# A change to a kernel

A Trainium2 kernel in Tile for eight cores. Each change is traced through the code before it is run; then its result is given, and at the end why.

## The inputs

From the reference program:

~~~python
D_MODEL = 2048
BATCH = 1
SEQ = 256
DEPTH = 1
ATT_HEAD_DIM = 128
ATT_HEADS = D_MODEL // ATT_HEAD_DIM
ATT_KV_HEADS = ATT_HEADS // 4
ATT_GROUP = ATT_HEADS // ATT_KV_HEADS
WINDOW = 128
BLOCK = 128
ROPE_THETA = 10000.0
RWKV_HEAD_DIM = 64
RWKV_HEADS = D_MODEL // RWKV_HEAD_DIM
RWKV_DIM = RWKV_HEADS * RWKV_HEAD_DIM
DECAY_LORA = max(32, int(round(1.8 * D_MODEL ** 0.5 / 32)) * 32)
ICLR_LORA = max(32, int(round(1.8 * D_MODEL ** 0.5 / 32)) * 32)
GATE_LORA = max(32, int(round(0.6 * D_MODEL ** 0.8 / 32)) * 32)
D_FF = 4 * D_MODEL
NORM_EPS = 1e-6
GN_EPS = 64e-5
MASK_VALUE = -1e30
Q_COLS = ATT_HEADS * ATT_HEAD_DIM
KV_COLS = ATT_KV_HEADS * ATT_HEAD_DIM
SHIFT_SIZES = [RWKV_DIM, RWKV_DIM, RWKV_DIM, DECAY_LORA, DECAY_LORA, ICLR_LORA, ICLR_LORA, GATE_LORA]
SHIFT_COLS = sum(SHIFT_SIZES)
IN_SIZES = [Q_COLS, KV_COLS, KV_COLS, SHIFT_COLS, D_MODEL, D_MODEL]
IN_COLS = sum(IN_SIZES)
kernel_name = 'hybrid_swa_rwkv7_sandwich_block'
def setup_float32(seed: int = 0) -> dict:
    key = jax.random.key(0)
    ks = jax.random.split(key, 26)
    f32 = jnp.float32
    nrm = lambda k, shape, scale: scale * jax.random.normal(k, shape, f32)
    gain = lambda k: 1.0 + 0.05 * jax.random.normal(k, (DEPTH, D_MODEL), f32)
    return {
        'x': jax.random.normal(ks[0], (BATCH, SEQ, D_MODEL), f32),
        'norm_pre_mix': gain(ks[1]),
        'w_in': nrm(ks[2], (DEPTH, D_MODEL, IN_COLS), D_MODEL ** -0.5),
        'mu_shift': jax.random.uniform(ks[3], (DEPTH, SHIFT_COLS), f32),
        'attn_sink': nrm(ks[4], (DEPTH, ATT_HEADS), 0.5),
        'w0_fwd': jax.random.uniform(ks[5], (DEPTH, RWKV_DIM), f32, -4.0, 0.5),
        'w_up_fwd': nrm(ks[6], (DEPTH, DECAY_LORA, RWKV_DIM), 0.1),
        'w0_bwd': jax.random.uniform(ks[7], (DEPTH, RWKV_DIM), f32, -4.0, 0.5),
        'w_up_bwd': nrm(ks[8], (DEPTH, DECAY_LORA, RWKV_DIM), 0.1),
        'a0_fwd': nrm(ks[9], (DEPTH, RWKV_DIM), 0.1),
        'a_up_fwd': nrm(ks[10], (DEPTH, ICLR_LORA, RWKV_DIM), 0.1),
        'a0_bwd': nrm(ks[11], (DEPTH, RWKV_DIM), 0.1),
        'a_up_bwd': nrm(ks[12], (DEPTH, ICLR_LORA, RWKV_DIM), 0.1),
        'g_up': nrm(ks[13], (DEPTH, GATE_LORA, RWKV_DIM), GATE_LORA ** -0.5),
        'k_k': 0.85 + nrm(ks[14], (DEPTH, RWKV_DIM), 0.05),
        'k_a': 1.0 + nrm(ks[15], (DEPTH, RWKV_DIM), 0.05),
        'r_k': nrm(ks[16], (DEPTH, RWKV_DIM), 0.1),
        'ln_x_gain': gain(ks[17]),
        'ln_x_bias': nrm(ks[18], (DEPTH, RWKV_DIM), 0.01),
        'w_out': nrm(ks[19], (DEPTH, D_MODEL, D_MODEL), D_MODEL ** -0.5),
        'norm_post_mix': gain(ks[20]),
        'norm_pre_ffn': gain(ks[21]),
        'w_ffn_up': nrm(ks[22], (DEPTH, D_MODEL, D_FF), D_MODEL ** -0.5),
        'w_ffn_down': nrm(ks[23], (DEPTH, D_FF, D_MODEL), D_FF ** -0.5),
        'norm_post_ffn': gain(ks[24]),
    }
def setup_float32(seed=0):
    import zlib
    import numpy as np
    out = dict(_drawn_inputs(seed))
    spreads = {}
    factors = {'attn_sink': 8.0, 'a0_fwd': 2.713, 'a0_bwd': 2.847, 'k_k': 3.049, 'ln_x_bias': 8.0}
    for name, (base, spread) in spreads.items():
        noise = np.random.default_rng([zlib.crc32(name.encode()), seed]).standard_normal(out[name].shape)
        drawn = base * np.exp(spread * noise) if base else spread * noise
        out[name] = __import__('jax').numpy.asarray(drawn.astype(out[name].dtype))
    for name, factor in factors.items():
        out[name] = (out[name] * factor).astype(out[name].dtype)
    return out
def setup_inputs():
    return {k: jnp.asarray(v).astype(jnp.bfloat16) for k, v in setup_float32(0).items()}
~~~

## The kernel

This version passes the check below. Parts that the changes do not touch are left out, as marked.

~~~python
import itertools
import math
import ml_dtypes
import numpy as np
import concourse.bass as bass
import concourse.tile as tile
from concourse import mybir
ALL = ("core_a", "core_b", "hbm")
BF = mybir.dt.bfloat16
F32 = mybir.dt.float32
AF = mybir.ActivationFunctionType
OP = mybir.AluOpType
# ... lines 13 to 17 left out
GN_EPS = 64e-5
# ... lines 19 to 30 left out
def _consts():
# ... lines 32 to 65 left out
    hsel = np.zeros((128, 2))
# ... lines 67 to 83 left out
def kernel(tc: tile.TileContext, ins: dict, outs: list) -> None:
    nc = tc.nc
    V, A, G, PE, SP = nc.vector, nc.scalar, nc.gpsimd, nc.tensor, nc.sync
# ... lines 87 to 91 left out
    with tc.tile_pool(name="sb", bufs=1) as sb, \
            tc.tile_pool(name="ps", bufs=1, space=bass.MemoryType.PSUM) as psp:
# ... lines 94 to 122 left out
        def S(shape, dt=BF, name=None):
            tag, bufs = share.get(name, (name, 1))
            return sb.tile(shape, dt, name=name, tag=tag, bufs=bufs)
# ... lines 126 to 128 left out
        pid = SP.partition_id()
        xin = S([128, 2, D], BF, "xin")
        xap = ins["x"][:, :, :].rearrange("o (b p) d -> p (o b) d", p=128)
        for b in range(2):
            SP.dma_start(out=xin[:, b, :], in_=xap[:, b, :])
        cps = [S([128, c_.shape[1]], BF, f"cp{i}") for i, c_ in enumerate(cdata)]
        voff = {}
        def rows(eng, stage, rw, base, names):
            for nm, key, n in names:
                eng.dma_start(out=stage[rw:rw + n, :], in_=ins[key][:, :].rearrange("o (r f) -> (o r) f", f=128))
                voff[nm] = base + rw
                rw += n
            return rw
        stA = S([16, 128], BF, "stageA")
        stM = S([7, 128], BF, "stageM")
# ... lines 144 to 149 stand in the diff
        p6 = pid % 6
        loff = 3072 + 6144 + p6 * 96 + (p6 // 5) * 32
        SP.dma_start(out=wl[:], in_=w2[:, :, bass.ds(loff, 128)])
        mu = ins["mu_shift"]
        voff["mul"], voff["mu"] = 16, 17
        SP.dma_start(out=stM[0:1, :], in_=mu[:, bass.ds(loff - 3072, 128)])
        SP.dma_start(out=stM[1:7, :], in_=mu[0, 0:6144].rearrange("(i c) -> i c", i=3)[:, bass.ds(pid * 256, 256)]
                     .rearrange("i (r f) -> i r f", f=128))
        wr = [S([128, 16, 256], BF, f"wr{i}") for i in range(3)]
        def wload(dst, off, n=2):
            st_ = 16 // n
            for h in range(n):
                SP.dma_start(out=dst[:, st_ * h:st_ * h + st_, :], in_=w2[:, st_ * h:st_ * h + st_, bass.ds(off, dst.shape[2])])
        wload(wr[1], 3072 + 2048 + pid * 256)
        SP.dma_start(out=cps[1][:], in_=cdram[1][:, :])
        wup = {}
        for d, sfx in enumerate(("fwd", "bwd")):
            for q in ("w", "a"):
# ... lines 168 to 177 stand in the diff
            return cps[i][:, o:o + n]
        EN = {mybir.EngineType.PE, mybir.EngineType.Activation, mybir.EngineType.DVE, mybir.EngineType.Pool}
        with tc.manual_schedule(engines=EN):
            vec = S([128, NV], F32, "vec")
            def vload(st_, n, base):
                vp = PB("ax", BF)
                PE.transpose(vp[:, 0:n], st_[0:n, :], K("ident")[0:n, 0:n])
                V.tensor_copy(vec[:, base:base + n], vp[:, 0:n])
            def vc(nm, i=0):
                return vec[:, voff[nm] + i:voff[nm] + i + 1]
            mhalf = S([128, 32], F32, "mhalf")
            G.memset(mhalf[:], -0.5)
            pads = {}
            for nm, n_ in (("l", 1), ("k", 2), ("r", 2)):
                pads[nm] = S([128, n_, 258], BF, f"pad{nm}" if n_ == 2 else "lpad")
                G.memset(pads[nm][:, :, 0:1], 0.0)
                G.memset(pads[nm][:, :, 257:258], 0.0)
            xsa, xsb, xms, xr = (S([128, 2], F32, n_) for n_ in ("xsa", "xsb", "xms", "xr"))
            xsq = S([128, 2, D], BF, "xsq")
            dg = [S([128, 128], BF, f"dg{b}") for b in range(2)]
            for b in range(2):
                A.activation(xsq[:, b, 1024:D], xin[:, b, 1024:D], AF.Square, accum_out=xsa[:, b:b + 1])
                V.tensor_tensor_reduce(xsq[:, b, 0:1024], xin[:, b, 0:1024], xin[:, b, 0:1024], 1.0, D * EPS, OP.mult, OP.add,
# ... lines 201 to 223 stand in the diff
            def proj_gen(dst, wt, n0, step=4):
                for kt in range(16):
                    PE.matmul(dst, wt[:, kt, n0:n0 + 128], xnT[:, kt, :], start=(kt == 0), stop=(kt == 15))
                    if kt % step == step - 1:
                        yield
# ... lines 229 to 238 stand in the diff
                eng.tensor_tensor(st, cpad[:, :, 0:256], cpad[:, :, 2:258], OP.add)
                yield
                for i in range(n):
                    V.scalar_tensor_tensor(out[:, i, :], st[:, i, :], hmu[:, mu0 + i:mu0 + i + 1], c1t[:, i, :],
                                           OP.mult, OP.add)
            def hn_stats(sq, sel):
                ps = PB("rw")
                for i in range(4):
                    PE.matmul(ps[:, 2 * i:2 * i + 2], sq[:, i * 128:i * 128 + 128], sel, start=True, stop=True)
                return ps
# ... lines 249 to 264 stand in the diff
                return t_[:].rearrange("p a t -> p (a t)")
            def c8(t_):
                return t_[:].rearrange("p a (c s) -> p (a c) s", s=C)
            def u3(ps):
                return ps[:].rearrange("p (u s) -> p u s", s=64)
            def bc(k, sl=slice(0, 64)):
                return K(k)[:, sl].unsqueeze(1).broadcast_to([128, 8, 64])
            def mm8(ps, *terms, order=None):
                for u in range(8):
                    o = order[u] if order else u
                    for h in range(2):
                        q = slice(64 * h, 64 * h + 64)
                        for i, (l_, r_) in enumerate(terms):
                            PE.matmul(ps[q, o * 64:o * 64 + 64], l_[q, u, :], r_[q, u, :], start=(i == 0),
                                      stop=(i == len(terms) - 1))
            def T8(nm):
                return S([128, 8, 64], BF, nm)
            rkv = {}
            for nm in "krv":
                rkv[nm] = S([128, 2, 256], BF, f"{nm}T")
            kT, rT, vT = rkv["k"], rkv["r"], rkv["v"]
            def rkv_gen(i):
                nm = "rkv"[i]
                if nm == "v":
                    pads[nm] = S([128, 2, 258], BF, f"pad{nm}")
                    G.memset(pads[nm][:, :, 0:1], 0.0)
# ... lines 291 to 302 stand in the diff
            V.tensor_scalar(omu[:], vec[:, voff["mul"]:voff["mul"] + 7], -1.0, 1.0, OP.mult, OP.add)
            hmu = S([128, 7], F32, "hmu")
            V.tensor_scalar(hmu[:], vec[:, voff["mul"]:voff["mul"] + 7], 0.5, None, OP.mult)
            lall = S([128, 8, 256], BF, "lall")
            kraw = S([128, 2, 256], BF, "kraw")
            ksq = S([128, 2, 256], BF, "ksq")
            gk = rkv_gen(1)
            thw = S([96, 2, 256], BF, "thw")
            def adv(g, n):
                for _ in range(n):
                    next(g)
            with tc.collective(replica_groups=GROUPS, shared_outs=[lall[:]], sems=1) as cc:
                lp = PB("pp")
                run(proj_gen(lp[:, 0:256], wl, 0))
# ... lines 317 to 323 stand in the diff
                def gated_dma(**kw):
                    d_ = SP.dma_start(**kw)
                    tc.add_manual_dep(d_.ins, gate_ins.ins.name, SYNC, reason="weights queue behind the LoRA exchange")
                def wload2(dst, off, n=2):
                    st_ = 16 // n
                    for h in range(n):
                        gated_dma(out=dst[:, st_ * h:st_ * h + st_, :], in_=w2[:, st_ * h:st_ * h + st_, bass.ds(off, dst.shape[2])])
# ... lines 331 to 341 left out
                gup = S([128, 2, 256], BF, "gup")
                gated_dma(out=gup[:], in_=ins["g_up"][:, :, :].rearrange("o (kt p) n -> p (o kt) n", p=128))
                wg = [S([128, 16, 256], BF, f"wg{i}") for i in range(2)]
                for i in range(2):
# ... lines 346 to 352 stand in the diff
                c2 = S([128, 2], F32, "c2")
                V.tensor_scalar(c2[:], vec[:, voff["ka"]:voff["ka"] + 2], 0.5, None, OP.mult)
                c1 = S([128, 2], F32, "c1")
                V.tensor_scalar(c1[:], vec[:, voff["ka"]:voff["ka"] + 2], -0.5, 1.0, OP.mult, OP.add)
                rkq = S([128, 2], F32, "rkq")
# ... lines 358 to 364 stand in the diff
            thz, tha, ld, L, e1, e2, e1x, e1i, e1l = ({} for _ in range(9))
            def low_rank(key, d, rhs):
                ps = PB("rw")
                for p in range(2):
                    PE.matmul(ps[:, p * 256:p * 256 + 256], wup[key, d][:, p * 128:p * 128 + 128], rhs,
                              start=True, stop=True)
                return ps
            def low_tanh(ps, d, bias0, tile_):
                for p in range(2):
                    A.activation(tile_[:, p, :], ps[:, p * 256:p * 256 + 256], AF.Tanh, scale=0.5,
                                 bias=hw0[:, bias0 + 2 * d + p:bias0 + 2 * d + p + 1])
            for d in range(2):
                thz[d] = S([128, 2, 256], F32, f"thz{d}")
                tha[d] = S([128, 2, 256], BF, f"tha{d}")
                ld[d] = S([128, 512], F32, f"ld{d}")
                e1[d] = S([128, 8, 66], BF, f"e1{d}")
                e2[d] = T8(f"e2{d}")
                L[d] = S([128, 513], F32, f"L{d}")
            G.memset(e1[0][:, :, 0:1], 1.0)
            G.memset(e1[1][:, :, 64:65], 1.0)
            G.memset(L[1][:, 0:1], 0.0)
            e1x[0], e1i[0], e1l[0] = e1[0][:, :, 0:64], e1[0][:, :, 1:65], e1[0][:, :, 64:65]
            e1x[1], e1i[1], e1l[1] = e1[1][:, :, 1:65], e1[1][:, :, 0:64], e1[1][:, :, 0:1]
# ... lines 388 to 434 stand in the diff
                G.tensor_tensor(KH[d][:], c8(kmod[d]), e2[d][:], OP.mult)
            RR, va = {}, S([128, 2, 128], BF, "va")
            def job_q():
                ps = PB("pp")
                for p in range(2):
                    yield from proj_gen(ps[:, p * 256:p * 256 + 256], wq, p * 128)
                A.activation(raw[:, 0:2, :], ps[:].rearrange("p (a t) -> p a t", a=2), AF.Copy)
                yield
            def job_k():
                ps = PB("pp")
                yield from proj_gen(ps[:, 0:256], wk, 0)
                A.activation(raw[:, 2, :], ps[:, 0:256], AF.Copy)
                yield
            def job_va():
                ps = PB("pp")
                yield from proj_gen(ps[:, 0:256], wv, 0)
                vr = S([128, 256], BF, "vraw")
                A.activation(vr[:], ps[:, 0:256], AF.Copy)
                yield
                tp = PB("pp", BF)
# ... lines 455 to 460 left out
            def job_gate(i):
                ps = PB("pp")
                for p in range(2):
                    yield from proj_gen(ps[:, p * 256:p * 256 + 256], wg[i], p * 128)
                A.activation(tg[i][:], ps[:], AF.Tanh, scale=0.5)
                yield
            qr = S([128, 3, 256], BF, "qkr")
            m1 = S([128, 512], BF, "m1")
            pT = S([128, 2, 2, 256], BF, "pT")
            def job_rope():
                qc = S([128, 3, 256], BF, "qkc")
                V.tensor_tensor(qc[:], raw[:], K("cos").unsqueeze(1).broadcast_to([128, 3, 256]), OP.mult)
                sw1 = PB("ax")
                PE.matmul(sw1[:], K("perm"), raw[:, 0:2, :].rearrange("p a t -> p (a t)"), start=True, stop=True)
                qs = S([128, 3, 256], BF, "qks")
                V.tensor_tensor(qs[:, 0:2, :], sw1[:].rearrange("p (a t) -> p a t", a=2),
                                K("sin").unsqueeze(1).broadcast_to([128, 2, 256]), OP.mult)
                yield
# ... lines 479 to 485 stand in the diff
                V.tensor_copy(sink32[:], sink[:])
                mx4, nm4, sm4, sk4, es4, den, rc, rch = (S([128, 4], F32, n_) for n_ in
                                                         ("mx4", "nm4", "sm4", "sk4", "es4", "den", "rc", "rch"))
                sc = S([128, 4, 256], F32, "sc")
                pr = S([128, 4, 256], BF, "pr")
                scale = 128 ** -0.5
                for h in range(2):
                    ps = PB("ax")
                    for b in range(2):
                        PE.matmul(ps[:, b * 256:b * 256 + 256], qr[:, h, b * 128:b * 128 + 128], qr[:, 2, :],
                                  start=True, stop=True)
                    for b in range(2):
                        i = 2 * h + b
                        V.tensor_tensor_reduce(sc[:, i, :], ps[:, b * 256:b * 256 + 256],
                                               K("amask")[:, b * 256:b * 256 + 256], scale, sink32[:, h:h + 1],
                                               OP.add, OP.max, mx4[:, i:i + 1])
                    c = slice(2 * h, 2 * h + 2)
                    V.tensor_scalar(nm4[:, c], mx4[:, c], -1.0, None, OP.mult)
                    V.tensor_tensor(sk4[:, c], nm4[:, c], sink32[:, h:h + 1].broadcast_to([128, 2]), OP.add)
                    yield
# ... lines 506 to 510 left out
                yield from job_bonus()
                V.tensor_tensor(den[:], sm4[:], es4[:], OP.add)
# ... lines 513 to 515 left out
                for i in range(4):
                    V.tensor_scalar(pn[:, i, :], pr[:, i, :], rch[:, i:i + 1], None, OP.mult)
                    if i % 2:
                        yield
                for h in range(2):
                    tp = PB("ax", BF)
                    for sblk in range(2):
                        for b in range(2):
                            PE.transpose(tp[:, sblk * 256 + b * 128:sblk * 256 + b * 128 + 128],
                                         pn[:, 2 * h + b, sblk * 128:sblk * 128 + 128], ident)
                    A.activation(pT[:, h], tp[:, 0:512].rearrange("p (a t) -> p a t", a=2), AF.Copy)
                    yield
            def job_pv():
                om = PB("ax")
                for h in range(2):
# ... lines 531 to 536 stand in the diff
            bv, gpc = S([128, 512], BF, "bv"), S([128, 512], BF, "gpc")
            def job_bonus():
                tgd = S([128, 2, 256], BF, "tgd")
                A.activation(tgd[:], lall[:, 4:6, :], AF.Tanh, scale=0.5)
                sgd = S([128, 2, 256], BF, "sgd")
                V.tensor_scalar(sgd[:], tgd[:], 0.5, 0.5, OP.mult, OP.add)
# ... lines 543 to 546 left out
                G.tensor_tensor(ks[:], kmod[0][:], kmod[1][:], OP.add)
                bq = S([128, 2, 256], BF, "bq")
                G.tensor_tensor(bq[:], ks[:], rr[:], OP.mult)
                gps = PB("ax")
                for p in range(2):
                    for kt in range(2):
                        PE.matmul(gps[:, p * 256:p * 256 + 256], gup[:, kt, p * 128:p * 128 + 128], sgd[:, kt, :],
                                  start=(kt == 0), stop=(kt == 1))
                A.activation(gpc[:], gps[:], AF.Copy)
                yield
# ... lines 557 to 561 left out
            def job_merge():
# ... lines 563 to 570 left out
                yield
            done = set()
            def jobs():
                yield from job_q()
                yield from job_k()
                done.add("qk")
                yield from job_va()
                done.add("va")
                yield from job_gate(1)
                done.add("g1")
                yield from job_gate(0)
                done.add("g0")
            def after(*need):
                while not done.issuperset(need):
                    yield
            def aux_jobs():
                yield from after("qk")
                yield from job_rope()
# ... lines 589 to 595 stand in the diff
                for _ in range(m):
                    next(as_, 0)
                for _ in range(n):
                    next(js, 0)
            lo, hi = slice(0, 64), slice(64, 128)
            st_, X2A, X1R, X2R, Z0, AS, KS, BS, DH, TK, TB = ({} for _ in range(11))
            def start(d):
                ps = PB("rw")
                mm8(ps, (BH[d], AA[d]))
                Q = T8(f"Q{d}_0")
                V.tensor_tensor(Q[:], u3(ps), bc(f"mb{d}", lo), OP.mult)
                ps = PB("rw")
                mm8(ps, (AA[d], BH[d]))
                P = T8(f"P{d}_0")
                V.tensor_tensor(P[:], u3(ps), bc(f"mp{d}"), OP.mult)
                st_[d] = [P, Q, None]
            def start_m(d):
                M = T8(f"M{d}_0")
                V.tensor_tensor(M[:], st_[d][1][:], bc("id64"), OP.add)
                st_[d][2] = M
            def level(d, lev):
                P, Q, M = st_[d]
                nP = nQ = None
                if lev <= 5:
                    ps = PB("rw")
                    mm8(ps, (Q, P))
                    nP = T8(f"P{d}_{lev}")
                    A.activation(nP[:], u3(ps), AF.Copy)
                if lev <= 4:
                    ps = PB("rw")
                    mm8(ps, (P, Q))
                    nQ = T8(f"Q{d}_{lev}")
                    if d == 0:
                        A.activation(nQ[:], u3(ps), AF.Copy)
                    else:
                        V.tensor_copy(nQ[:], u3(ps))
                if lev >= 2:
                    ps = PB("rw")
                    mm8(ps, (P, M))
                    nM = T8(f"M{d}_{lev}")
                    V.tensor_tensor(nM[:], u3(ps), M[:], OP.add)
                    M = nM
                st_[d] = [nP, nQ, M]
            alt = itertools.cycle(("ex", "yb"))
            def tr8(nm, src, scale=1.0, eng=A):
                tp = PB(next(alt), BF)
                for u in range(8):
                    for h in range(2):
                        q = slice(64 * h, 64 * h + 64)
                        PE.transpose(tp[q, u * 64:u * 64 + 64], src[q, u, :], ident[q, q])
                o = T8(nm)
                tv = tp[:, 0:512].rearrange("p (u s) -> p u s", s=C)
                if eng is A:
                    A.activation(o[:], tv, AF.Copy, scale=scale)
                else:
                    V.tensor_scalar(o[:], tv, scale, None, OP.mult)
                return o
            def masked(nm, lhsT, rhs, mask, pool):
                ps = PB(next(alt))
                mm8(ps, (lhsT, rhs))
                o = T8(nm)
                if pool:
                    rw_ = T8(nm + "w")
                    A.activation(rw_[:], u3(ps), AF.Copy)
                    G.tensor_tensor(o[:], rw_[:], mask, OP.mult)
                else:
                    V.tensor_tensor(o[:], u3(ps), mask, OP.mult)
                return o
            def tails(d):
                TK[d], TB[d] = T8(f"tk{d}"), T8(f"tb{d}")
                G.tensor_tensor(TB[d][:], BH[d][:], e1l[d].broadcast_to([128, 8, 64]), OP.mult)
                G.tensor_tensor(TK[d][:], KH[d][:], e1l[d].broadcast_to([128, 8, 64]), OP.mult)
                DH[d] = T8(f"dh{d}")
                G.tensor_tensor(DH[d][:], bc("id64"), e1l[d].broadcast_to([128, 8, 64]), OP.mult)
            def z0(d):
                ps = PB(next(alt))
                mm8(ps, (X2A[d], vS))
# ... lines 673 to 680 stand in the diff
                            L[1][:, 0:512].rearrange("p (c s) -> p c s", s=C), OP.subtract)
            A.activation(e1i[1], Lb[:], AF.Exp, scale=-0.5 * DEC)
# ... lines 683 to 723 stand in the diff
                    q = slice(64 * h, 64 * h + 64)
# ... lines 725 to 740 stand in the diff
                ps = PB("rw")
                mm8(ps, *terms, order=order)
                t_ = T8(nm)
                if add is not None:
                    V.tensor_tensor(t_[:], u3(ps), add[:], OP.add)
                elif eng is A:
                    A.activation(t_[:], u3(ps), AF.Copy)
                else:
# ... lines 749 to 768 stand in the diff
            fill(2)
            def g3(d, k):
                return GG[d][:].rearrange("p (a c) s -> p a c s", a=2)[:, :, k, :]
            def state(k, cur):
                sp_ = PB("rw")
                for d in range(2):
                    c = 3 - k if d else k
                    for p in range(2):
                        o = (2 * d + p) * 64
                        for h in range(2):
                            q = slice(64 * h, 64 * h + 64)
                            PE.matmul(sp_[q, o:o + 64], HT[d][q, 4 * p + c, :], cur[d][q, p, :], start=True, stop=True)
                nxt = {}
                for d in range(2):
                    sn = S([128, 2, 64], BF, f"S{d}_{k}")
                    V.tensor_tensor(sn[:], sp_[:, 128 * d:128 * d + 128].rearrange("p (c s) -> p c s", s=64), g3(d, k), OP.add)
# ... lines 785 to 787 left out
            cur.append(state(1, cur[1]))
            fill(2)
            yb = PB("yb")
            for d in range(2):
                for u in range(8):
                    for h in range(2):
                        q = slice(64 * h, 64 * h + 64)
                        PE.matmul(yb[q, u * 64:u * 64 + 64], U0[d][q, u, :], X1R[d][q, u, :], start=(d == 0 and u == 0),
                                  stop=False, skip_group_check=True)
            cur.append(state(2, cur[2]))
            fill(1)
            for d in range(2):
                for u in range(8):
                    for h in range(2):
                        q = slice(64 * h, 64 * h + 64)
                        PE.matmul(yb[q, u * 64:u * 64 + 64], vS[q, u, :], X2R[d][q, u, :], start=False, stop=False,
                                  skip_group_check=True)
            for k in range(1, 4):
                for d in range(2):
                    c = 3 - k if d else k
                    for p in range(2):
                        u = 4 * p + c
                        for h in range(2):
                            q = slice(64 * h, 64 * h + 64)
                            PE.matmul(yb[q, u * 64:u * 64 + 64], cur[k][d][q, p, :], RT[d][q, u, :], start=False,
# ... lines 813 to 829 stand in the diff
            V.tensor_tensor(flat(mg), yn[:], cst[:], OP.add)
        wuap = ins["w_ffn_up"][:, :, :].rearrange("o (kt p) n -> p (o kt) n", p=128)
        wu = [S([128, 4, 1024], BF, f"wu{h}") for h in range(4)]
        for h in range(4):
            SP.dma_start(out=wu[h][:], in_=wuap[:, 4 * h:4 * h + 4, :])
        wdap = ins["w_ffn_down"][:, :, :].rearrange("o (kt p) n -> p (o kt) n", p=128)
        wd = [S([128, 2, D], BF, f"wd{h}") for h in range(4)]
        for h in range(4):
            SP.dma_start(out=wd[h][:], in_=wdap[:, 2 * h:2 * h + 2, :])
        xq = S([128, 512], BF, "xq")
        SP.dma_start(out=xq[:], in_=ins["x"][:, :, :].rearrange("o t (q f) -> (o t q) f", f=512)[bass.ds(pid * 128, 128), :])
        gb = {}
        for nm in ("norm_post_mix", "norm_pre_ffn", "norm_post_ffn"):
            t_ = S([128, 512], BF, f"g_{nm}")
            SP.dma_start(out=t_[:], in_=ins[nm][0, :].rearrange("(q f) -> q f", f=512).partition_broadcast(32))
            gb[nm] = t_
        def rows_reduce(nm, lhs, rhs, nk, pool_tag):
# ... lines 847 to 851 left out
            with tc.collective(replica_groups=GROUPS, shared_outs=rcv, sems=4) as cc:
                incs = []
                for n in range(4):
# ... lines 855 to 862 left out
                    incs.append(cc.remote_dma_broadcast_einops(rcv[n], snd[n], remote_sem=cc.sems[n],
# ... lines 864 to 873 left out
        SP.dma_start(out=b4[:], in_=b4d[:, :])
# ... lines 875 to 899 left out
        with tc.collective(replica_groups=GROUPS, shared_outs=[h_ for h_ in halls], sems=2) as cc:
            incs = []
            for i in range(2):
# ... lines 903 to 912 left out
                incs.append(cc.remote_dma_broadcast_einops(halls[i], hnT[:], remote_sem=cc.sems[i],
# ... lines 914 to 941 left out
        with tc.collective(replica_groups=GROUPS, shared_outs=[o_ for o_ in oalls], sems=2) as cc:
            incs = []
            for i in range(2):
# ... lines 945 to 947 left out
                incs.append(cc.remote_dma_broadcast_einops(oalls[i], fo[:], remote_sem=cc.sems[i],
# ... lines 949 to 953 left out
~~~

## The check

Each version is built for the chip and then run in the instruction-level simulator with its race detector on. The run must end, and the outputs must be finite and agree with the reference within bounds. A version can fail by a data race, a semaphore race, a deadlock, NaN or inf, wrong values, a read of memory that it has not written, or a refusal by the build. The simulator fills memory that was never written with NaN and refuses most reads of bytes that still belong to an earlier tile. Tile gives a tile its slot at its first write; tiles of one tag take their slots in the order in which the code first writes them, while other ready work may be reordered; a deadlock over slots is found when the kernel is built.

## Change 1, to the kernel above

~~~diff
--- before.py
+++ after.py
@@ -144,6 +144,10 @@
         stB = S([18, 128], BF, "stageB")
         rows(A, stA, 0, 0, [("pre", "norm_pre_mix", 16)])
         A.dma_start(out=cps[0][:], in_=cdram[0][:, :])
+        rb = rows(G, stB, 0, 23, [("w00", "w0_fwd", 2), ("w01", "w0_bwd", 2), ("a00", "a0_fwd", 2), ("a01", "a0_bwd", 2)])
+        rb = rows(G, stB, rb, 23, [("kk", "k_k", 2), ("ka", "k_a", 2), ("rk", "r_k", 2), ("lng", "ln_x_gain", 2),
+                                    ("lnb", "ln_x_bias", 2)])
+        NV = 23 + rb
         pid = SP.partition_id()
         w2 = ins["w_in"][:, :, :].rearrange("o (kt p) n -> p (o kt) n", p=128)
         wl = S([128, 16, 128], BF, "wl")
@@ -168,10 +172,6 @@
                 t_ = S([96, 256], BF, f"{q}up{d}")
                 SP.dma_start(out=t_[:], in_=ins[f"{q}_up_{sfx}"][0, :, :])
                 wup[q, d] = t_
-        rb = rows(SP, stB, 0, 23, [("w00", "w0_fwd", 2), ("w01", "w0_bwd", 2), ("a00", "a0_fwd", 2), ("a01", "a0_bwd", 2)])
-        rb = rows(SP, stB, rb, 23, [("kk", "k_k", 2), ("ka", "k_a", 2), ("rk", "r_k", 2), ("lng", "ln_x_gain", 2),
-                                    ("lnb", "ln_x_bias", 2)])
-        NV = 23 + rb
         SP.dma_start(out=wr[0][:, 0:8, :], in_=w2[:, 0:8, bass.ds(3072 + pid * 256, 256)])
         def K(k):
             i, o, n = coff[k]
@@ -201,23 +201,26 @@
                                        xsb[:, b:b + 1])
                 V.tensor_scalar(xms[:, b:b + 1], xsa[:, b:b + 1], xsb[:, b:b + 1], 1.0 / D, OP.add, OP.mult)
                 G.tensor_tensor(xr[:, b:b + 1], xms[:, b:b + 1], mhalf[:, 0:1], OP.pow)
-                G.tensor_scalar(dg[b][:], K("ident"), xr[:, b:b + 1], None, OP.mult)
                 if b == 0:
                     vload(stA, 16, 0)
+                    A.activation(dg[0][:], K("ident"), AF.Copy, scale=xr[:, 0:1])
             xnT = S([128, 16, T], BF, "xnT")
             for b in range(2):
                 for g, tag in enumerate((("rw", "rw", "rw", "yb"), ("pp", "pp", "ex", "rw"))[b]):
                     tp = PB(tag)
+                    if b == 1 and g == 0:
+                        A.activation(dg[1][:], K("ident"), AF.Copy, scale=xr[:, 1:2])
                     for j in range(4):
                         kt = 4 * g + j
                         PE.matmul(tp[:, j * 128:j * 128 + 128], xin[:, b, kt * 128:kt * 128 + 128], dg[b][:],
                                   start=True, stop=True)
-                    if g % 2 == 0:
-                        V.tensor_tensor(xnT[:, 4 * g:4 * g + 4, b * 128:b * 128 + 128],
-                                        tp[:].rearrange("p (j t) -> p j t", j=4),
-                                        vec[:, 4 * g:4 * g + 4].unsqueeze(2).broadcast_to([128, 4, 128]), OP.mult)
-                    else:
-                        for j in range(4):
+                    n_ = 4 if g % 2 == 0 else (0, 2)[g == 3]
+                    if n_:
+                        V.tensor_tensor(xnT[:, 4 * g:4 * g + n_, b * 128:b * 128 + 128],
+                                        tp[:, 0:128 * n_].rearrange("p (j t) -> p j t", j=n_),
+                                        vec[:, 4 * g:4 * g + n_].unsqueeze(2).broadcast_to([128, n_, 128]), OP.mult)
+                    if g % 2:
+                        for j in range(n_, 4):
                             A.activation(xnT[:, 4 * g + j, b * 128:b * 128 + 128], tp[:, j * 128:j * 128 + 128], AF.Copy,
                                          scale=vc("pre", 4 * g + j))
             ident = K("ident")
@@ -229,10 +232,10 @@
             def run(gen):
                 for _ in gen:
                     pass
-            def shift(ps, cpad, c1t, st, out, mu0, n, eng):
+            def shift(ps, cpad, c1t, st, out, mu0, n, eng, ceng):
                 A.activation(cpad[:, :, 1:257], ps, AF.Copy)
                 for i in range(n):
-                    if n == 1:
+                    if ceng is V:
                         V.tensor_scalar(c1t[:, i, :], ps[:, i, :], omu[:, mu0 + i:mu0 + i + 1], None, OP.mult)
                     else:
                         A.activation(c1t[:, i, :], ps[:, i, :], AF.Copy, scale=omu[:, mu0 + i:mu0 + i + 1])
@@ -249,16 +252,13 @@
             def hn_rstd(ps, fin, nm):
                 s8 = S([128, 8], F32, nm + "s8")
                 V.tensor_scalar(s8[:], ps[:, 0:8], fin[0], None, fin[1])
-                r8 = S([128, 8], F32, nm + "r8")
+                r8 = S([128, 8], BF, nm + "r8")
                 G.tensor_tensor(r8[:], s8[:], mhalf[:, 0:8], OP.pow)
-                yield
-                rb8 = S([128, 8, 64], BF, nm + "rb")
-                V.tensor_copy(rb8[:], r8[:].unsqueeze(2).broadcast_to([128, 8, 64]))
-                yield rb8
-            def hn_bcast(rb8):
+                return r8
+            def hn_bcast(r8):
                 out = PB("rw")
                 for i in range(4):
-                    PE.matmul(out[:, i * 128:i * 128 + 128], rb8[:, 2 * i:2 * i + 2, :].rearrange("p a s -> p (a s)"),
+                    PE.matmul(out[:, i * 128:i * 128 + 128], r8[:, 2 * i:2 * i + 2].unsqueeze(2).broadcast_to([128, 2, 64]),
                               ident, start=True, stop=True)
                 return out
             def flat(t_):
@@ -291,12 +291,23 @@
                     G.memset(pads[nm][:, :, 257:258], 0.0)
                 pad = pads[nm]
                 ps = PB("pp")
+                ps3 = ps[:].rearrange("p (i t) -> p i t", i=2)
+                c1t = S([128, 2, 256], BF, f"c1{nm}")
+                st = S([128, 2, 256], BF, f"st{nm}")
+                parts = []
                 for p in range(2):
                     yield from proj_gen(ps[:, p * 256:p * 256 + 256], wr[i], p * 128)
-                c1t = S([128, 2, 256], BF, f"c1{nm}")
-                st = S([128, 2, 256], BF, f"st{nm}")
-                yield from shift(ps[:].rearrange("p (i t) -> p i t", i=2), pad, c1t, st[:], rkv[nm], 1 + 2 * i, 2,
-                                 V if nm == "k" else G)
+                    o = slice(p, p + 1)
+                    parts.append(shift(ps3[:, o], pad[:, o], c1t[:, o], st[:, o], rkv[nm][:, o], 1 + 2 * i + p, 1,
+                                       V if nm == "k" else G, V if nm == "v" else A))
+                    next(parts[-1])
+                    if nm == "k":
+                        run(parts[-1])
+                        V.tensor_scalar(kraw[:, p, :], kT[:, p, :], vc("kk", p), None, OP.mult)
+                        V.tensor_tensor(ksq[:, p, :], kraw[:, p, :], kraw[:, p, :], OP.mult)
+                yield
+                for g in parts:
+                    run(g)
                 yield
             vload(stM, 7, 16)
             omu = S([128, 7], F32, "omu")
@@ -317,7 +328,7 @@
                 lc1 = S([128, 1, 256], BF, "lc1")
                 lst = S([128, 1, 256], BF, "lst")
                 lora = S([128, 1, 256], BF, "lora")
-                run(shift(lp[:, 0:256].rearrange("p (i t) -> p i t", i=1), pads["l"], lc1, lst[:], lora, 0, 1, V))
+                run(shift(lp[:, 0:256].rearrange("p (i t) -> p i t", i=1), pads["l"], lc1, lst[:], lora, 0, 1, V, V))
                 inc = cc.remote_dma_broadcast_einops(lall[:], lora[:, 0, :], remote_sem=cc.sems[0], repeat="R p f -> S p R f")
                 gate = S([128, 1], BF, "gate")
                 gate_ins = G.memset(gate[:], 0.0)
@@ -346,7 +357,6 @@
                     wload2(wg[i], 9856 + i * 2048 + pid * 256, 1)
                 wo = S([128, 2, D], BF, "wo")
                 gated_dma(out=wo[:], in_=ins["w_out"][:, :, :].rearrange("o (kt p) n -> p (o kt) n", p=128))
-                adv(gk, 5)
                 vload(stB, rb, 23)
                 hw0 = S([128, 8], F32, "hw0")
                 V.tensor_scalar(hw0[:], vec[:, voff["w00"]:voff["w00"] + 8], 0.5, None, OP.mult)
@@ -358,7 +368,7 @@
                 V.tensor_scalar(rkq[:], vec[:, voff["rk"]:voff["rk"] + 2], 0.25, None, OP.mult)
                 lnh = S([128, 4], F32, "lnh")
                 V.tensor_scalar(lnh[:], vec[:, voff["lng"]:voff["lng"] + 4], 0.5, None, OP.mult)
-                adv(gk, 3)
+                adv(gk, 8)
                 cc.wait_inc(cc.sems[0], inc, acquire=[lall[:]])
             gr, gv = rkv_gen(0), rkv_gen(2)
             A.activation(thw[:], lall[0:96, 0:2, :], AF.Tanh)
@@ -388,47 +398,44 @@
             V_scan = {0: (K("cmask"), OP.mult), 1: (mhalf[:, 0:1].broadcast_to([128, 512]), OP.max)}
             def scan(d):
                 V.tensor_tensor_scan(L[d][:, 1:513], V_scan[d][0], ld[d][:], 0.0, V_scan[d][1], OP.add)
+            ta1, w, AA, BH, ft, kmod, KH = ({} for _ in range(7))
+            def rate(d):
+                ta1[d], w[d] = T8(f"ta1{d}"), T8(f"w{d}")
+                V.tensor_scalar(ta1[d][:], c8(tha[d]), 1.0, None, OP.add)
+                V.tensor_tensor(w[d][:], ta1[d][:], e2[d][:], OP.mult)
             zp0 = low_rank("w", 0, thw[:, 0, :])
             zp1 = low_rank("w", 1, thw[:, 1, :])
             ap0 = low_rank("a", 0, lall[0:96, 2, :])
             adv(gk, 1)
-            run(gk)
-            for p in range(2):
-                V.tensor_scalar(kraw[:, p, :], kT[:, p, :], vc("kk", p), None, OP.mult)
-            V.tensor_tensor(ksq[:], kraw[:], kraw[:], OP.mult)
             low_tanh(zp0, 0, 0, thz[0])
+            low_tanh(zp1, 1, 0, thz[1])
+            low_tanh(ap0, 0, 4, tha[0])
+            adv(gr, 2)
+            kst = hn_stats(flat(ksq), K("hsel"))
+            kn8 = hn_rstd(kst, (1e-24, OP.max), "kn")
+            adv(gr, 1)
             V.tensor_scalar(ld[0][:], flat(thz[0]), 1.0, None, OP.add)
-            low_tanh(zp1, 1, 0, thz[1])
-            G.tensor_scalar(ld[1][:], flat(thz[1]), 1.0, None, OP.add)
-            low_tanh(ap0, 0, 4, tha[0])
-            adv(gr, 4)
-            kst = hn_stats(flat(ksq), K("hsel"))
-            chain = hn_rstd(kst, (1e-24, OP.max), "kn")
-            next(chain)
+            scan(0)
             ap1 = low_rank("a", 1, lall[0:96, 3, :])
-            scan(0)
-            adv(gr, 2)
-            rb8 = next(chain)
-            krp = hn_bcast(rb8)
-            adv(gr, 2)
             A.activation(e1i[0], L[0][:, 1:513].rearrange("p (c s) -> p c s", s=C), AF.Exp, scale=-0.5 * DEC)
             A.activation(e2[0][:], L[0][:, 1:513].rearrange("p (c s) -> p c s", s=C), AF.Exp, scale=0.5 * DEC)
+            adv(gr, 2)
+            rate(0)
+            krp = hn_bcast(kn8)
+            adv(gr, 3)
             low_tanh(ap1, 1, 4, tha[1])
             adv(gr, 1)
             raw = S([128, 3, 256], BF, "qkraw")
             kkT = S([128, 2, 256], BF, "kkT")
             V.tensor_tensor(flat(kkT), flat(kraw), krp[:], OP.mult)
-            ta1, w, AA, BH, ft, kmod, KH = ({} for _ in range(7))
             def operands(d):
-                AA[d], ta1[d], w[d], BH[d] = T8(f"aa{d}"), T8(f"ta1{d}"), T8(f"w{d}"), T8(f"bh{d}")
-                V.tensor_scalar(ta1[d][:], c8(tha[d]), 1.0, None, OP.add)
+                AA[d], BH[d] = T8(f"aa{d}"), T8(f"bh{d}")
                 V.tensor_tensor(AA[d][:], c8(kkT), e1x[d], OP.mult)
-                V.tensor_tensor(w[d][:], ta1[d][:], e2[d][:], OP.mult)
                 V.tensor_tensor(BH[d][:], c8(kkT), w[d][:], OP.mult)
             def kside(d):
                 ft[d] = S([128, 2, 256], BF, f"ft{d}")
                 for p in range(2):
-                    A.activation(ft[d][:, p, :], tha[d][:, p, :], AF.Identity, scale=c2[:, p:p + 1], bias=c1[:, p:p + 1])
+                    V.tensor_scalar(ft[d][:, p, :], tha[d][:, p, :], c2[:, p:p + 1], c1[:, p:p + 1], OP.mult, OP.add)
                 kmod[d] = S([128, 2, 256], BF, f"km{d}")
                 G.tensor_tensor(kmod[d][:], kT[:], ft[d][:], OP.mult)
                 KH[d] = T8(f"kh{d}")
@@ -479,7 +486,7 @@
                 sw2 = PB("ax")
                 PE.matmul(sw2[:, 0:256], K("perm"), raw[:, 2, :], start=True, stop=True)
                 V.tensor_tensor(qs[:, 2, :], sw2[:, 0:256], K("sin"), OP.mult)
-                G.tensor_tensor(qr[:], qc[:], qs[:], OP.add)
+                V.tensor_tensor(qr[:], qc[:], qs[:], OP.add)
                 yield
             def job_att():
                 sink32 = S([128, 2], F32, "sink32")
@@ -531,6 +538,8 @@
                     for sblk in range(2):
                         PE.matmul(om[:, h * 256:h * 256 + 256], va[:, sblk, :], pT[:, h, sblk, :],
                                   start=(sblk == 0), stop=(sblk == 1))
+                yield
+                yield from after("g0")
                 V.scalar_tensor_tensor(m1[:], tga[:], 1.0, om[:], OP.add, OP.mult)
                 V.tensor_tensor(cst[:], bgt[:], m1[:], OP.add)
                 yield
@@ -589,7 +598,7 @@
                 yield from job_att()
                 yield from after("g1")
                 yield from job_merge()
-                yield from after("va", "g0")
+                yield from after("va")
                 yield from job_pv()
             js, as_ = jobs(), aux_jobs()
             def fill(n, m=1):
@@ -673,8 +682,8 @@
                 Z0[d] = T8(f"z0{d}")
                 A.activation(Z0[d][:], u3(ps), AF.Copy)
             operands(0)
-            kside(0)
             start(0)
+            V.tensor_scalar(ld[1][:], flat(thz[1]), 1.0, None, OP.add)
             scan(1)
             Lb = S([128, 8, 64], F32, "Lb")
             V.tensor_tensor(Lb[:], L[1][:, 1:513].rearrange("p (c s) -> p c s", s=C)[:, :, 63:64].broadcast_to([128, 8, 64]),
@@ -683,41 +692,36 @@
             A.activation(e2[1][:], Lb[:], AF.Exp, scale=0.5 * DEC)
             adv(gv, 4)
             start_m(0)
+            kside(0)
             level(0, 1)
+            rate(1)
             operands(1)
+            adv(gv, 4)
+            level(0, 2)
+            start(1)
+            start_m(1)
+            adv(gv, 1)
             kside(1)
-            adv(gv, 4)
-            start(1)
+            fill(2, 0)
+            level(0, 3)
+            tails(0)
+            level(1, 1)
             run(gr)
             for d in range(2):
                 RR[d] = T8(f"rr{d}")
                 V.tensor_tensor(RR[d][:], c8(rT), e1i[d], OP.mult)
-            start_m(1)
-            adv(gv, 1)
-            level(0, 2)
-            fill(2, 0)
-            level(1, 1)
-            tails(0)
+            fill(3, 0)
+            level(0, 4)
+            tails(1)
+            fill(1, 0)
+            level(1, 2)
+            run(gv)
             AS[0] = tr8("as0", AA[0])
-            fill(1, 0)
-            level(0, 3)
-            fill(2, 0)
-            level(1, 2)
-            tails(1)
-            AS[1] = tr8("as1", AA[1])
-            fill(1, 0)
-            X1R[0] = masked("x1r0", BH[0], RR[0], bc("mb0", hi), True)
-            level(0, 4)
-            fill(2, 0)
+            fill(2)
+            level(0, 5)
+            X2A[0] = masked("x2a0", KH[0], AA[0], bc("mx0", lo), False)
+            fill(1)
             level(1, 3)
-            X2A[0] = masked("x2a0", KH[0], AA[0], bc("mx0", lo), False)
-            fill(1, 0)
-            BS[0] = tr8("bS0", TB[0], -0.5, V)
-            level(0, 5)
-            fill(1, 0)
-            level(1, 4)
-            X2A[1] = masked("x2a1", KH[1], AA[1], bc("mx1", lo), False)
-            run(gv)
             vc8, tp = c8(vT), PB(next(alt))
             for u in range(8):
                 for h in range(2):
@@ -725,16 +729,15 @@
                     PE.matmul(tp[q, u * 64:u * 64 + 64], vc8[q, u, :], K("cen")[q, q], start=True, stop=True)
             vS = T8("vS")
             A.activation(vS[:], u3(tp), AF.Copy)
+            fill(2)
+            level(0, 6)
+            AS[1] = tr8("as1", AA[1])
             fill(1)
-            KS[0] = tr8("kS0", TK[0], 1.0, V)
-            level(0, 6)
+            level(1, 4)
             z0(0)
-            level(1, 5)
+            BS[0] = tr8("bS0", TB[0], -0.5, V)
             fill(1)
-            BS[1] = tr8("bS1", TB[1], -0.5, V)
-            X1R[1] = masked("x1r1", BH[1], RR[1], bc("mb1", hi), True)
-            z0(1)
-            MT = {d: st_[d][2] for d in range(2)}
+            MT = {0: st_[0][2]}
             rev = [4 * p + 3 - c for p in range(2) for c in range(4)]
             U0, W, RT, HT, GG = ({} for _ in range(5))
             def batch(nm, terms, add, eng, order=None):
@@ -749,20 +752,28 @@
                     V.tensor_copy(t_[:], u3(ps))
                 return t_
             W[0] = batch("wW0", [(MT[0], AS[0])], None, V)
+            X1R[0] = masked("x1r0", BH[0], RR[0], bc("mb0", hi), True)
+            level(1, 5)
             U0[0] = batch("u00", [(MT[0], Z0[0])], None, A)
+            KS[0] = tr8("kS0", TK[0], 1.0, V)
+            X2A[1] = masked("x2a1", KH[1], AA[1], bc("mx1", lo), False)
+            fill(2)
+            HT[0] = batch("ht0", [(W[0], BS[0])], DH[0], V)
             level(1, 6)
             MT[1] = st_[1][2]
+            GG[0] = batch("gg0", [(KS[0], vS), (BS[0], U0[0])], None, A)
+            z0(1)
+            BS[1] = tr8("bS1", TB[1], -0.5, V)
+            fill(2)
+            W[1] = batch("wW1", [(MT[1], AS[1])], None, V)
+            X1R[1] = masked("x1r1", BH[1], RR[1], bc("mb1", hi), True)
+            U0[1] = batch("u01", [(MT[1], Z0[1])], None, A)
             KS[1] = tr8("kS1", TK[1], 1.0, V)
-            fill(2)
-            HT[0] = batch("ht0", [(W[0], BS[0])], DH[0], V)
-            GG[0] = batch("gg0", [(KS[0], vS), (BS[0], U0[0])], None, A)
-            W[1] = batch("wW1", [(MT[1], AS[1])], None, V)
-            U0[1] = batch("u01", [(MT[1], Z0[1])], None, A)
-            fill(2)
-            X2R[0] = masked("x2r0", KH[0], RR[0], bc("mx0", hi), True)
             RT[0] = batch("rt0", [(W[0], X1R[0])], RR[0], V)
+            fill(1)
             HT[1] = batch("ht1", [(W[1], BS[1])], DH[1], V)
             GG[1] = batch("gg1", [(KS[1], vS), (BS[1], U0[1])], None, A, rev)
+            X2R[0] = masked("x2r0", KH[0], RR[0], bc("mx0", hi), True)
             fill(2)
             X2R[1] = masked("x2r1", KH[1], RR[1], bc("mx1", hi), True)
             RT[1] = batch("rt1", [(W[1], X1R[1])], RR[1], V)
@@ -813,17 +824,14 @@
                                       stop=(k == 3), skip_group_check=True)
             ysq = S([128, 512], BF, "ysq")
             A.activation(ysq[:], yb[:], AF.Square)
-            fill(2, 2)
+            fill(1, 0)
             yst = hn_stats(ysq[:], K("hmean"))
-            ych = hn_rstd(yst, (GN_EPS, OP.add), "gn")
-            next(ych)
-            fill(4, 3)
-            rb8 = next(ych)
-            yrp = hn_bcast(rb8)
+            gn8 = hn_rstd(yst, (GN_EPS, OP.add), "gn")
             fill(1000, 0)
-            run(as_)
             ycg = S([128, 512], BF, "ycg")
             V.tensor_tensor(ycg[:], yb[:], gl[:], OP.mult)
+            run(as_)
+            yrp = hn_bcast(gn8)
             yn = S([128, 512], BF, "yn")
             V.tensor_tensor(yn[:], ycg[:], yrp[:], OP.mult)
             mg = S([128, 2, 256], BF, "mg")
~~~

### Trace

1. The hunks in order.
 - Setup: the `stB` row loads move from SP to the G queue and earlier; `NV` is set earlier.
 - Norm: `dg` moves from G to A (`AF.Copy` with `scale=xr`); the g==3 tile is split between V and A.
 - `shift` gains `ceng`. `hn_rstd` returns a BF `r8`; `hn_bcast` uses a step-0 broadcast of it as lhsT.
 - `rkv_gen` runs one shift generator per half, and writes `kraw`/`ksq` inside.
 - The `adv(gk, ..)` counts change; the block before `operands` is reordered; `rate` is new; `ft` moves to V; `qr` add moves to V.
 - `job_pv` yields before the gate use; `aux_jobs` drops "g0" from its wait.
 - The level/start/masked/batch order changes, and with it the `ex`/`yb`/`rw` tag order. The end moves `run(as_)` before `hn_bcast`.

2. `rows(G, stB, 0, 23, ...)`: four names of two rows fill 0..7 and return `rb`=8; the second call gives 5×2=10, so `rb`=18, matching `stB` [18,128]. `NV`=41, and `vload(stB, rb, 23)` writes columns 23..40. `ins[...]` is bf16 into BF, a plain copy legal from G. `vec` reads `NV` later. The first `rows` call is on A and its base is 0, with "pre" at 0..15, `mul` 16, `mu` 17..22. This closes.

3. Is `dg[0]` computed before its inputs? `xr[:,0:1]` is written by the G pow, then A reads it. The tile `dg[1]` is written at b==1, g==0, before its matmul, and `xr[:,1:2]` was written in the earlier loop. ScalarE accepts a `[128,1]` scale pointer. For g==3, `n_`=2: V writes kt 12,13; A writes 14,15. For g==1, `n_`=0: A writes 4..7. For even g, `n_`=4 and the A loop is skipped. All 16 kt are written for both b. V and A share the bank of `tp` at g==3; the Tile page says same-bank pairs of two engines are serialized.

4. Are `omu`, `hmu`, `kraw`, `ksq` available in `rkv_gen`? `kraw` and `ksq` are allocated before `gk = rkv_gen(1)` and the body starts at the first `next`. The read `vc("kk", p)` takes `vec` column `23+8+p`, filled only by `vload(stB, rb, 23)`. The order of `next(gk)` calls therefore decides. Now `adv(gk, 5)` before `vload(stB)` is removed and `adv(gk, 8)` follows it. Lines 331 to 341 are left out, and the printed text shows no earlier `adv`.

5. Count yields of `gk`: `proj_gen` yields at kt=3,7,11,15, so 4 per half. Eight advances stop at the second half's fourth yield; the first half's shift has been traced between yield 4 and 5. The `next(parts[-1])` call runs up to the yield in `shift`, then `run` finishes it, writing `kT[:, p, :]`. The trip i=0 of `range(n)` with n=1 uses `mu0 + i` = 1+2i+p = 3 and 4 for k; formerly 3 with i=0,1. Equal. The ninth, `adv(gk, 1)`, does p=1's shift, `kraw`, `ksq`, then the bare yield. After that `for g in parts: run(g)` meets exhausted generators, so leaving `gk` unfinished loses nothing.

6. Does `shift` per half write every byte? `pad[:, o]` is [128,1,258], `cpad[:, :, 1:257]` gets 256 columns; `cpad[:, :, 0:256]` and `2:258` read the edges memset earlier ("l", "k", "r" at the top, "v" inside). `eng.tensor_tensor` on G reads SBUF only. `c1t` with `ceng` V reads `ps` in PSUM on V; for v `ceng` is V and for k, r it is A. The hunk's sliced APs accept `[:, :, 1:257]`, and `st[:, o]` replaces `st[:]`. In `gk` the p=1 matmuls write the bank of `ps` while A reads the p=0 half; same tile, serialized. Does start=True of p=1 hurt p=0? That clears bits, not data, and group p=0 has stopped.

7. `gr`: yields 1..8 from projection, 9 bare, 10 final. Before `operands`: 2+1+2+3+1=9, so both `next(parts)` are done at the ninth, with `run(gr)` later finishing `rT` before `RR`. `gv`: 4+4+1=9, then `run(gv)` before `vc8 = c8(vT)`. No `next` exceeds ten yields, so no StopIteration.

8. Tag `pp`: `lp`, gk, gr, gv, then jobs. Could two streams' tiles be open with too few slots? `gr`'s last reads of `ps` are the pads copies and `c1t`, all traced by the ninth advance. For `gv`, p=1's are traced at its ninth advance, before `fill(2, 0)` opens `job_q`'s `ps`. So `pp` tiles are read out before `job_q` writes. `gv` opens at `adv(gv, 4)`, after `gr`'s ninth. `gk`'s readers end at its ninth, before `adv(gr, 2)`. Even with one slot this closes.

9. Tag `rw`: `kst` is written, read by `hn_rstd`'s V op at once. `ap1` is then read only after `krp = hn_bcast(kn8)`: `low_rank("a",1)` opens, `krp` opens, `low_tanh(ap1)` reads, then `flat(kkT)` reads `krp`. The earlier three, `zp0, zp1, ap0`, opened together in the passing code too; here the maximum is three, with all three read before `kst`. Closes.

10. `rate(0)` reads `tha[0]` (written by `low_tanh(ap0)`) and `e2[0]`, written by A just before. `rate(1)` reads `tha[1]` and `e2[1]`, whose Exp comes from `Lb`, before `adv(gv, 4)`. `scan(1)` follows the `ld[1]` write on V. `ta1`, `w` are tiles by the names `ta1{d}` and `w{d}`. The `share` map is left out (lines 94 to 122), so any shared tags with new first-write order cannot be examined.

11. `hn_bcast`: lhsT `r8[:, 2i:2i+2].unsqueeze(2).broadcast_to([128,2,64])` has steps 1 and 0, count 128, in BF; `ident` is BF. Partition step stays one row. Weight column step zero lies within the Trainium skill's range for a fast weight load in the TensorE page. G writes BF from F32 input: rounding is the same bf16 rounding that `rb8` had. Values unchanged.

12. Tag `ex`/`yb` via `alt`: each `tr8`, `masked`, `z0` and the `vS` matmul is read before the next call. Then the end: `yb = PB("yb")` stays open until `ycg`. The count of `next(alt)` only alternates. Transients complete themselves.

13. Tag `ax` in `job_pv`: `om` is held over `yield from after("g0")`. Does another `ax` tile open meanwhile? Aux jobs are sequential and `job_pv` is last; `vload` uses are earlier. At the end `fill(1000, 0)` runs all main jobs, adding "g0", then `run(as_)` drains. `job_merge` runs only after "g1". `tga` needs the unseen lines.

14. Does `run(as_)` spin if "g0" is absent? `fill(1000, 0)` exhausts `js` first. `cst` is read by `mg` after `run(as_)`. `gl` is read by `ycg` now before `run(as_)`: who writes `gl`? The printed text shows no write; lines 557 to 570 hold `job_bonus` and `job_merge` bodies. If either writes `gl`, it must have been traced.

15. Count the aux advances. `fill` m=1 calls: 2,1,2,1 (through `BS[0]`): `fill(2)`, `fill(1)`, `fill(2)`, `fill(1)`, `fill(1)` = 5; batches: 2, 2, 1, 2 = 4, making 9; then `fill(2)` after the X2R/RT batches, `fill(2)` and `fill(1)` in the state part, plus lines 785 to 787 unseen: about 12 or 13. Formerly there were `fill(2,2)` and `fill(4,3)`, and `run(as_)` preceded `ycg`.

16. Aux yields needed: rope 2 yields (one visible, one end), `job_att` 2 head yields, unseen 506 to 510, then bonus at least 1 visible yield plus unseen, pn 2, tp 2, merge 1 or more. Main progress gates: `fill(2,0)+fill(3,0)+fill(1,0)` = 6 main steps, and q takes 9 (8+1), k 5, so "qk" needs the 15th main `next`. Main: 6, then 2→8, 1→9, 2→11, 1→12, 1→13, then 2→15, 2→17. Within each `fill` aux runs before main, so the first seven aux steps spin in `after`. Step 8 onward begins rope: `fill(1)`, `fill(2)`, `fill(2)`, `fill(2)`, `fill(1)` and a possible one more give about 5 or 6 real aux steps after the seventh: rope 2, att heads 2, and one or two of lines 506 to 510.

17. So at `V.tensor_tensor(ycg[:], yb[:], gl[:], ...)` bonus, which evacuates `gps` to `gpc`, has probably not been traced. `gl` logically is the gate path times `lnh`; if it is made from `gpc` within bonus (543 to 561) or merge, the read precedes the write in program order. Tile orders by trace, so `gl` would be read unwritten. Could `gl` instead be written before? `gpc`, the only printed G-branch product, is written in bonus; `gl` must also be allocated outside a generator for `kernel` to see it, near left-out lines. The old order `run(as_)` before `ycg` fits such a dependency.

18. Does `fill(1000, 0)` help? Its m is 0, so `next(as_, 0)` never runs there. The main jobs print no call into aux. So nothing printed closes the gap.

19. Weighing: projections, pads, slots and broadcast all close. The `ycg` read of `gl`, moved above `run(as_)` while the aux advances shrank by five, is the standing suspicion; on the printed counts its producer is traced later. A first read of a tile with no earlier write is the forecast failure, certain on every schedule if `gl` is written in the aux jobs, whose writing line is left out.

Verdict before the run: it reads memory that it has not written, or goes out of bounds (chance of passing: 30 in 100).

### Result

The version was refused by the build.

~~~text
AssertionError: matmul: the stationary operand (lhsT) lowers to [[8, 128], [1, 2], [0, 64]], which must be a [K, M] pattern with exactly one free dimension (got 3 dims including the partition dim); slice or rearrange lhsT so its free dims merge (the compiler back end: "RHS AP can only have one free dimension")
~~~

## Trying a fix

The message refuses the stationary operand of a matmul. Its [8, 128] is the partition step and count of an eight-column tile; [1, 2] and [0, 64] are two free dimensions. The change produces this in `hn_bcast`: `r8[:, 2 * i:2 * i + 2].unsqueeze(2).broadcast_to([128, 2, 64])`. Columns 0 to 63 repeat one value and 64 to 127 the next, so steps 1 and 0 cannot merge. Step 11 of the trace counted 128 columns and passed them as one run. The old `rb8` held them in memory, and its `p a s -> p (a s)` view was one run of 128. A repair can give the array such a run. One copy inside `hn_bcast` does so for both callers and keeps the BF `r8` and the plain return of `hn_rstd`; each caller passes its own tile name.

~~~diff
--- before.py
+++ after.py
@@ -256,8 +256,10 @@
                 G.tensor_tensor(r8[:], s8[:], mhalf[:, 0:8], OP.pow)
                 return r8
-            def hn_bcast(r8):
+            def hn_bcast(r8, nm):
+                rb8 = S([128, 8, 64], BF, nm + "rb")
+                V.tensor_copy(rb8[:], r8[:].unsqueeze(2).broadcast_to([128, 8, 64]))
                 out = PB("rw")
                 for i in range(4):
-                    PE.matmul(out[:, i * 128:i * 128 + 128], r8[:, 2 * i:2 * i + 2].unsqueeze(2).broadcast_to([128, 2, 64]),
+                    PE.matmul(out[:, i * 128:i * 128 + 128], rb8[:, 2 * i:2 * i + 2, :].rearrange("p a s -> p (a s)"),
                               ident, start=True, stop=True)
                 return out
@@ -422,5 +424,5 @@
             adv(gr, 2)
             rate(0)
-            krp = hn_bcast(kn8)
+            krp = hn_bcast(kn8, "kn")
             adv(gr, 3)
             low_tanh(ap1, 1, 4, tha[1])
@@ -832,5 +834,5 @@
             V.tensor_tensor(ycg[:], yb[:], gl[:], OP.mult)
             run(as_)
-            yrp = hn_bcast(gn8)
+            yrp = hn_bcast(gn8, "gn")
             yn = S([128, 512], BF, "yn")
             V.tensor_tensor(yn[:], ycg[:], yrp[:], OP.mult)
~~~

The matmul again reads [1, 128] from a written BF tile, as in the passing kernel, so this refusal goes. Names, shapes and space of `knrb` and `gnrb` are those of the passing kernel. The larger risk was hidden behind the refusal: `ycg` reads `gl` before `run(as_)`, and `fill(1000, 0)` advances no aux job. If `gl` is written in `job_merge`, which waits for "g1", likely it is unwritten there. That keeps the chance low. Chance of passing: 36 in 100.

The patched version read memory that it had not written, or went out of bounds.

~~~text
concourse.bass_interp.WorkerFailure: Worker process crashed during simulation: 1 (exit code 1), 2 (exit code 1), 3 (exit code 1), 4 (exit code 1), 5 (exit code 1), 6 (exit code 1), 7 (exit code 1), 8 (exit code 1)
Worker 1 raised RuntimeError: Attempt to read data for sbuf tensor gl_472 (id: 90) accessed memory that's uninitialized
(The other workers' errors are in this exception's `raised`, and on stderr.)
~~~

### A second try, on top of the first

The stationary-operand refusal is gone; a second fault, which it hid and steps 15 to 18 suspected, now shows. Worker 1 reads `gl`, number 472, unwritten, in `V.tensor_tensor(ycg[:], yb[:], gl[:], OP.mult)`. The write is not printed; it likely stands in `job_merge`, behind `after("g1")`. "g1" needs 9 + 5 + at least 5 + 9 yields, so it is set at the 29th main step or later. The printed `fill` calls before `fill(1000, 0)` make 26, and that call sets "g1" but advances no aux job. The change moved `ycg` above `run(as_)` and cut `fill(2, 2)` and `fill(4, 3)`, which had held five aux steps. A repair must advance the aux jobs past the write of `gl` before the read. Putting `run(as_)` back above `ycg` does so whichever aux job writes `gl`, and leaves the other reorderings alone.

~~~diff
--- before.py
+++ after.py
@@ -831,7 +831,7 @@
             gn8 = hn_rstd(yst, (GN_EPS, OP.add), "gn")
             fill(1000, 0)
+            run(as_)
             ycg = S([128, 512], BF, "ycg")
             V.tensor_tensor(ycg[:], yb[:], gl[:], OP.mult)
-            run(as_)
             yrp = hn_bcast(gn8, "gn")
             yn = S([128, 512], BF, "yn")
~~~

`fill(1000, 0)` sets every name in `done`, so `run(as_)` ends without spinning and writes `gl` and `cst` before `ycg` and `mg` read them, the passing order. `yb` stays open longer, but no printed aux job takes that tag. `yrp` still opens after the drain. What remains is a tile shared through the left-out `share` map, whose reordered first writes could meet a late read, or a further hidden fault. Building and reaching `gl` in simulation weighs for passing. Chance of passing: 82 in 100.

The patched version passed the check.

The pass confirms both repairs together, not every reordering alone, and the patched version was not run on a chip. It cures the read of `gl`; that `job_merge` writes it is a guess at left-out lines. Given up are `rb8`'s removal, which the first patch took back, and `ycg` ahead of `job_pv`. If the guess holds, `ycg` could instead follow `job_merge`, with `job_pv` drained later.

## Why change 1 failed

The deciding rule comes from the build's message: the stationary operand must have exactly one free dimension, so its free dims must merge; here steps 1 and 0 cannot. Before the change, the copy into `rb8` and its `rearrange` met that rule.

The second rule comes from the check: a tile must be written before it is read, and a generator's writes exist only once it has been advanced past them. The drain of the aux jobs ahead of `ycg` had ensured that.

On a chip. The build refuses this version, so no program exists and nothing reaches a chip.

The trace in hindsight. Step 11 went wrong. It tested the partition step, the dtype and "the Trainium skill's range for a fast weight load". That range concerns one column step; this operand has two. Whether they merge was never asked, though the removed `rearrange("p a s -> p (a s)")` showed that the old operand was flattened.

Step 16 miscounts. "qk" is set on the fifteenth main `next`, in the sixth fill that advances both streams. Each such fill makes one aux step, so six spin, not seven, and the seventh enters rope. Step 19 repeats the error of step 11 when it counts the broadcast among the things that close. Its "shrank by five" is also wrong: the removed `fill(2, 2)` and `fill(4, 3)` held five aux advances, but the code up to `RT[1]` now has nine fills that advance aux where it had five, so, apart from `run(as_)`, the printed advances before `ycg` fall only from 13 to 12.

Steps 17 to 19 forecast the unwritten read of `gl`, and the first try's run bore it out once the refusal was gone. The refusal came first because it is raised while the kernel is built. Which aux job writes `gl` stays unprinted; the patched version shows that draining them all before `ycg` is enough.

To carry over. When a change replaces a materialised lhsT with a broadcast view, write out its step and count pairs and test that the free dims merge into one. When it moves a read above the drain of a generator, count whether the writer has been advanced by then.
